# A change to a kernel

A Trainium2 kernel in raw Bass. Each change is traced through the code before it is run; then its result is given, and at the end why.

## The inputs

From the reference program:

~~~python
D_MODEL = 1024
BATCH = 1
SEQ = 512
DEPTH = 4
N_MIXERS = 3
EXPAND = 2
D_INNER = EXPAND * D_MODEL
CONF_KERNEL = 31
SHORT_KERNEL = 3
FOX_HEADS = 16
FOX_HEAD_DIM = D_INNER // FOX_HEADS
Q_BLOCK = 128
NORM_EPS = 1e-6
N_A = (DEPTH + 2) // 3
N_B = (DEPTH + 1) // 3
N_C = DEPTH // 3
DEPTH_2 = 1
HEAD_DIM = 64
N_HEADS_A = 8
N_IDX_HEADS = 8
IDX_DIM = 32
TOPK_TOKENS = 256
N_HEADS_B = 8
N_KV_GROUPS_B = 2
HEADS_PER_GROUP = N_HEADS_B // N_KV_GROUPS_B
CMP_BLOCK = 32
CMP_STRIDE = 16
CMP_HIDDEN = 128
SLC_BLOCK = 64
N_SLC_BLOCKS = 16
WINDOW = 512
FORCED_SCORE = 1.0e4
N_BUCKETS = 32
MAX_DISTANCE = 128
D_FF = 4 * D_MODEL
Q_BLOCK_A = 128
Q_BLOCK_B = 64
EPS = 1e-6
W_QA = N_HEADS_A * HEAD_DIM
W_KA = HEAD_DIM
W_VA = HEAD_DIM
W_QI = N_IDX_HEADS * IDX_DIM
W_KI = IDX_DIM
W_WI = N_IDX_HEADS
W_QB = N_HEADS_B * HEAD_DIM
W_KVB = 6 * N_KV_GROUPS_B * HEAD_DIM
W_GB = 3 * N_HEADS_B
W_GATE = 2 * D_MODEL
_drawn_inputs = setup_inputs
def setup_inputs(seed=0):
    out = dict(first_inputs(seed))
    for name, value in second_inputs(seed + 1).items():
        if name != "x":
            out[name + "_2"] = value
    return out
def setup_inputs(seed=0):
    import zlib
    import numpy as np
    out = dict(_drawn_inputs(seed))
    spreads = {}
    factors = {'a_conv_b': 3.935,
     'a_ln_b': 7.112,
     'b_q_norm': 3.692,
     'b_k_norm': 4.119,
     'norm_mix_2': 5.909,
     'cmp_pe_k_2': 8.0,
     'cmp_pe_v_2': 4.081,
     'norm_mlp_2': 3.504,
     'norm_final_2': 2.719}
    for name, (base, spread) in spreads.items():
        noise = np.random.default_rng([zlib.crc32(name.encode()), seed]).standard_normal(out[name].shape)
        drawn = base * np.exp(spread * noise) if base else spread * noise
        out[name] = __import__('jax').numpy.asarray(drawn.astype(out[name].dtype))
    for name, factor in factors.items():
        out[name] = (out[name] * factor).astype(out[name].dtype)
    return out
~~~

## The kernel

This version passes the check below. Parts that the changes do not touch are left out, as marked.

~~~python
from contextlib import ExitStack
import numpy as np
import concourse.bass as bass
from concourse import mybir
ALU = mybir.AluOpType
ACT = mybir.ActivationFunctionType
F32 = mybir.dt.float32
F32R = mybir.dt.float32r
P = 128
T = 512
NB = T // P
D = 1024
KD = D // P
E = 2048
# ... lines 15 to 18 left out
PAD = TAPS - 1
# ... lines 20 to 22 left out
NDIST = T + P
# ... lines 24 to 31 left out
class Queue:
    def __init__(self, sem):
        self.sem, self.n, self.ops, self.seen = sem, 0, [], {}
    def wait(self, *waits):
        for sem, value in flat(waits):
            if self.seen.get(sem, 0) < value:
                self.seen[sem] = value
                self.ops.append((None, sem, value))
    def do(self, fn, *waits):
        self.wait(*waits)
        self.n += 1
        self.ops.append((fn, self.sem, 1))
        return (self.sem, self.n)
# ... lines 45 to 47 left out
    def dma(self, out, in_, line, *waits):
        self.wait(*waits)
        line.n += 16
        self.ops.append((lambda e: e.dma_start(out, in_), line.sem, 16))
        return (line.sem, line.n)
# ... lines 53 to 65 left out
        self.t, self.free = t, []
# ... lines 67 to 70 left out
def build_program(nc, x, a_norm, a_w_in, a_conv_w, a_conv_b, a_ln_g, a_ln_b, a_w_out, b_norm,
# ... lines 72 to 75 left out
    with ctx:
        def sb(name, cols, dt=F32):
# ... lines 78 to 80 left out
        def line(name):
            return Line(sem(name))
        X = sb("X", KD * T)
        WR = sb("WR", 2 * 2048)
        HH = sb("HH", 8 * T, F32R)
        HL = sb("HL", 8 * T, F32R)
        WH = sb("WH", 2 * 2048, F32R)
        WL = sb("WL", 2 * 2048, F32R)
# ... lines 89 to 91 left out
        ident = sb("ident", P)
# ... lines 93 to 97 left out
        CW = sb("CW", 2 * 496)
        SM = sb("SM", 512)
        HT = sb("HT", 2 * T)
        SQ = sb("SQ", 2 * T)
        DG = sb("DG", 2 * T)
        AR = sb("AR", 21500)
        banks = [Bank(ctx.enter_context(nc.psum_tensor(f"ps{i}", [P, T], F32))) for i in range(8)]
        pe, dve, act, pool, sp = (Queue(sem(f"s_{n}")) for n in ("pe", "dve", "act", "pool", "sp"))
        l_ld = line("l_ld")
        l_w = [line("l_w0"), line("l_w1")]
        l_b = line("l_b")
        l_b2 = line("l_b2")
        l_out = line("l_out")
        l_m = [line(f"l_m{i}") for i in range(4)]
        def t3(ap, a):
            return ap.rearrange("p (a b) -> p a b", a=a)
        def xs(k):
            return X[:, k * T:(k + 1) * T]
        def ar(o, n=T):
            return AR[:, o:o + n]
        small_at = [0]
        def small(n):
            if small_at[0] + n > 512:
                small_at[0] = 0
            o = small_at[0]
            small_at[0] += n
            return SM[:, o:o + n]
        def mms(group, *waits):
            pe.wait(*waits)
            for n, (o, l, r, st, sp_) in enumerate(group):
                fn = lambda e, o=o, l=l, r=r, st=st, sp_=sp_: e.matmul(
                    o, l, r, start=st, stop=sp_, skip_group_check=True)
                if n == len(group) - 1:
                    return pe.do(fn)
                pe.quiet(fn)
        def transposes(group, *waits):
            pe.wait(*waits)
            for n, (o, i, idn) in enumerate(group):
                fn = lambda e, o=o, i=i, idn=idn: e.transpose(o, i, idn)
                if n == len(group) - 1:
                    return pe.do(fn)
                pe.quiet(fn)
        def activ(o, i, f, *waits, **kw):
            return act.do(lambda e: e.activation(o, i, f, **kw), *waits)
        def copy_a(o, i, *waits, **kw):
            return activ(o, i, ACT.Copy, *waits, **kw)
        def tt(q, o, a, b, op, *waits):
            return q.do(lambda e: e.tensor_tensor(o, a, b, op), *waits)
        def ts(q, o, a, s1, s2, op0, op1, *waits):
            if op1 is None:
                return q.do(lambda e: e.tensor_scalar(o, a, s1, None, op0), *waits)
            return q.do(lambda e: e.tensor_scalar(o, a, s1, s2, op0, op1), *waits)
        def stt(o, a, s, b, op0, op1, *waits):
            return dve.do(lambda e: e.scalar_tensor_tensor(o, a, s, b, op0, op1), *waits)
        def copy_v(o, i, *waits):
            return dve.do(lambda e: e.tensor_copy(o, i), *waits)
        def copy_p(o, i, *waits):
            return pool.do(lambda e: e.tensor_copy(o, i), *waits)
        specs = []
        def cols(w, *runs):
            specs.append(("in", w, runs))
# ... lines 159 to 164 left out
        def layer_a_chunks(j):
            for i in range(KE):
                cols(a_w_in[j], (i * P, P), (E + i * P, P))
            for i in range(KE // 2):
                cols(a_w_in[j], (2 * E + 256 * i, 256))
# ... lines 170 to 172 left out
        cols(b_w_in[0], (4 * E, 16))
        for i in range(KE // 2):
            cols(b_w_in[0], (3 * E + 256 * i, 256))
        for h in range(16):
            if h % 4 == 0:
                deep(b_w_in[0], 2 * E + h * P, 0)
                deep(b_w_in[0], 2 * E + h * P, 4)
            cols(b_w_in[0], (h * P, P), (E + h * P, P))
        for k in range(0, KE, 2):
            rows(b_w_out[0], k)
        for i in range(KE):
            cols(c_w_in[0], (2 * E + i * P, P), (i * P, P))
            cols(c_w_in[0], (E + i * P, P), (3 * E + i * P, P))
        for k in range(0, KE, 2):
            rows(c_w_out[0], k)
# ... lines 188 to 200 stand in the diff
        for i in range(8):
            cols(w2in, (2240 + 256 * i, 256))
        for quad in range(2):
            wide(w_branch_a[0], 512 * quad)
            wide(w_branch_b[0], 512 * quad)
        for k in range(0, KD, 2):
            rows(w_out[0], k)
        for i in range(16):
            cols(w_mlp_in[0], (256 * i, 256))
# ... lines 210 to 212 left out
        at = [0]
        def halves(kind, tile, i, width):
            t = tile[:, (i % 2) * 2048:(i % 2 + 1) * 2048]
            if kind == "in":
                t = t.rearrange("p (k c) -> p k c", k=8)
                if width <= 128:
                    return [t[:, :, 0:width]]
                return [t[:, :, 0:128], t[:, :, 128:width]]
            t = t.rearrange("p (k c) -> p k c", k=2 if kind == "out" else 4)
            if kind == "out":
# ... lines 223 to 226 left out
        def load(i):
            if i >= len(specs):
                return
            kind, w, what = specs[i]
# ... lines 231 to 233 left out
            c.width = 256
            if kind == "in":
                dst = slot.rearrange("p (k c) -> p k c", k=8)
                src = w.rearrange("(k p) n -> p k n", p=P)
                o = 0
                for c0, n in what:
                    c.landed = sp.dma(dst[:, :, o:o + n], src[:, :, c0:c0 + n], l_w[i % 2], before)
                    o += n
                c.width = o
            elif kind == "out":
                src = w.rearrange("(k p) n -> p k n", p=P)[:, what:what + 2, :]
                c.landed = sp.dma(slot.rearrange("p (k c) -> p k c", k=2), src, l_w[i % 2], before)
            else:
                c0, k0 = what if kind == "deep" else (what, 0)
                src = w.rearrange("(k p) n -> p k n", p=P)[:, k0:k0 + 4, c0:c0 + 512]
                c.landed = sp.dma(slot.rearrange("p (k c) -> p k c", k=4), src, l_w[i % 2], before)
        def split(i):
            if i >= len(specs):
                return
            c, kind = chunks[i], specs[i][0]
# ... lines 254 to 259 stand in the diff
                b = tt(pool, l, r, h, ALU.subtract, a, last)
                c.ready.append([a, b])
            c.taken = [a, b]
            load(i + 2)
        def next_chunk():
            i = at[0]
            at[0] += 1
            if i == 0:
                split(0)
            split(i + 1)
            return chunks[i]
        ready_h = [None] * 8
        def hs(tile, k, sl=slice(0, T)):
            return tile[:, k * T + sl.start:k * T + sl.stop]
        def gemm(c, half, o, *waits):
            group = []
            for k in range(8):
                for n, (w, h) in enumerate(((c.hi, HH), (c.hi, HL), (c.lo, HH))):
                    group.append((o, w[half][:, k, :], hs(h, k), k == 0 and n == 0, k == 7 and n == 2))
            pe.wait(c.ready[half], *waits)
# ... lines 280 to 292 stand in the diff
            if use_ln:
                t1 = activ(s, v, ACT.Ln, t0)
                t2 = activ(y, s, ACT.Exp, t1, scale=-0.5)
            else:
                t1 = activ(s, v, ACT.Sqrt, t0)
                t2 = dve.do(lambda e: e.reciprocal(y, s), t1)
            t3_ = tt(dve, a, y, v, ALU.mult, t2)
            t4 = tt(dve, b, a, y, ALU.mult, t3_)
            t5 = ts(dve, c, b, -0.5, 1.5, ALU.mult, ALU.add, t4)
            return r, tt(dve, r, y, c, ALU.mult, t5), t0
# ... lines 303 to 310 left out
        def column_sums(o, tile, first, last, *waits):
            return mms([(o[:, tb:tb + 1], tile[:, tb * P:(tb + 1) * P], ones[:, 0:1], first and tb == 0, last)
                        for tb in range(NB)], *waits)
        def diagonal(col, ready):
# ... lines 315 to 320 left out
        def spread(diag, o, *waits):
            i, dg, made = diag
            dg_free[i] = mms([(o, ones[:, :], dg, True, True)], made, *waits)
# ... lines 324 to 332 left out
        def normalise(g):
            st, bc = banks[6], banks[7]
            r, t, read = mean_square(st)
# ... lines 336 to 347 left out
        def project(nk, tile):
            slot_free = [h_free[0]] * 8
            c = None
            for k in range(nk):
                src, made = tile(k)
# ... lines 353 to 357 left out
                for n in range(8):
                    sl = slice(n * P, (n + 1) * P)
# ... lines 360 to 375 left out
        g1 = pool.do(lambda e: e.affine_select(out=ident[:, :], in_=ident[:, :], compare_op=ALU.not_equal, fill=1.0,
                                               base=0, pattern=[[-1, P]], channel_multiplier=1), g0)
        g2 = pool.do(lambda e: e.affine_select(out=SM0, in_=SM0, compare_op=ALU.is_ge, fill=NEG,
                                               base=0, pattern=[[-1, P]], channel_multiplier=1), g0)
# ... lines 380 to 414 left out
        table = ar(5400, 16)
# ... lines 416 to 430 left out
        b.free = [v2]
# ... lines 432 to 438 left out
        b1, b2 = banks[4], banks[6]
# ... lines 440 to 442 left out
        t1 = copy_v(gd[0:16, 0:T], b1[0:16, :], t)
        t2 = copy_v(gd[0:16, T:NDIST], b2[0:16, 0:P], t)
        b1.free, b2.free = [t1], [t2]
        scratch = nc.dram_tensor("bias_by_distance", (16, NDIST), F32).ap()
        bias_out = pool.dma(scratch, gd[0:16, :], l_b, t2)
        pool.wait(bias_out)
        VQ = sb("VQ", 1)
        bq_t = ts(dve, VQ[:, :], va["q_norm"], P ** -0.5, None, ALU.mult, None, v1)
        def layer_a(j):
# ... lines 452 to 531 left out
            def pump(n):
                while n > 0 and work:
                    try:
                        next(work[0])
                        n -= 1
                    except StopIteration:
                        work.pop(0)
            def statistics(behind):
                while stats["n"] < KE - behind and conv_done[min(stats["n"] + behind, KE - 1)] is not None:
# ... lines 541 to 543 left out
                    first = sums.free if i == 0 else None
# ... lines 545 to 561 left out
            for i in range(KE):
                c = next_chunk()
                bv, bg = banks[2 * (i % 2)], banks[2 * (i % 2) + 1]
# ... lines 565 to 604 left out
            r, t, read = rsqrt_small(var, NB, 1.0 / E, False, q)
            b0, b1 = banks[0], banks[1]
            q = tt(dve, mr, mu, r, ALU.mult, t, qm)
            t0 = spread(diagonal(r, t), b0[:, :], b0.free)
            t1 = spread(diagonal(mr, q), b1[:, :], b1.free)
# ... lines 610 to 621 left out
        LP = {}
        lp_free = {}
        def softmax_rows(key, logits, bias, n, at_, made, bank):
            p = LP["tiles"][at_][:, 0:n]
# ... lines 626 to 631 left out
        def layer_b():
            normalise(va["b_norm"])
            o = 0
            def take(n):
                nonlocal o
                o += n
                return ar(o - n, n)
            Z = [take(T) for _ in range(KE)]
            V = [take(NB * T) for _ in range(2)]
            PT = [take(1280) for _ in range(2)]
            LP["tiles"] = [take((i + 1) * P) for i in range(NB)]
            lp_free.clear()
            RAW = [take(T) for _ in range(2)]
            QN = [take(T) for _ in range(2)]
            KN = [take(T) for _ in range(2)]
            CB = [take(T) for _ in range(2)]
            NEGC = take(T)
            SELH = take(2 * P)
            LF = take(64)
            FB = take(16)
            tri = RAW[0]
            fb = pool.dma(FB, bass.AP(b_f_bias.tensor, 0, [[0, P], [1, 16]]), l_b2, h_free[0])
            g = pool.do(lambda e: e.memset(tri, 1.0), h_free[0])
            tri_ready = pool.do(lambda e: e.affine_select(out=tri[:, 0:P], in_=tri[:, 0:P], compare_op=ALU.is_ge,
                                                          fill=0.0, base=0, pattern=[[1, P]],
                                                          channel_multiplier=-1), g)
# ... lines 658 to 664 stand in the diff
                t1 = tt(dve, f[:, tb * 16:(tb + 1) * 16], b[:, tb * 16:(tb + 1) * 16], FB, ALU.add, t, fb)
            b.free = [t1]
            t2 = activ(ab, f, ACT.Abs, t1)
            t2 = activ(ex, ab, ACT.Exp, t2, scale=-1.0)
            t2 = activ(ab, ex, ACT.Ln, t2, bias=1.0)
            t3_ = ts(dve, mn, f, 0.0, None, ALU.min, None, t1)
            t4 = tt(dve, LF, mn, ab, ALU.subtract, t2, t3_)
            raw_free = [None, None]
            z_ready = [None] * KE
            for i in range(KE // 2):
                c = next_chunk()
                for half in range(2):
                    n = 2 * i + half
                    b = banks[n % 4]
                    t = gemm(c, half, b[:, :], b.free)
                    z_ready[n] = activ(Z[n], b[:, :], ACT.Silu, t)
                    b.free = [z_ready[n]]
                c.used = t
                if i == 1:
                    b = banks[6]
                    t = mms([(b[0:16, tb * P:T], LF[:, tb * 16:(tb + 1) * 16], tri[:, 0:T - tb * P],
                              tb == 0, tb == NB - 1) for tb in range(NB)], t4, tri_ready, b.free)
                    negc = copy_a(NEGC[0:16, :], b[0:16, :], t, scale=-1.0)
# ... lines 688 to 694 left out
            def values(h):
                s = (h // 4) % 2
                for part_ in range(2):
                    c = next_chunk()
                    for tb in range(NB):
                        b = banks[tb]
                        sl = slice(tb * P, (tb + 1) * P)
                        group = []
                        for kk in range(4):
                            k = 4 * part_ + kk
                            wh, wl = c.hi[kk // 2][:, kk % 2, :], c.lo[kk // 2][:, kk % 2, :]
# ... lines 706 to 728 left out
            def statistics(h):
# ... lines 730 to 735 left out
                rs, t, read = rsqrt_small(b[:, 0:8], 8, 1.0 / P, True, t)
# ... lines 737 to 778 left out
            def turn(h, i):
# ... lines 780 to 786 left out
                dst = PT[s][:, off[i]:off[i] + n]
# ... lines 788 to 834 left out
        def layer_c():
# ... lines 836 to 838 left out
            cs = [ar(o + i * T) for i in range(2)]
# ... lines 840 to 844 left out
            for i in range(KE):
# ... lines 846 to 848 left out
                b0, b1, b2, b3 = banks[4 * s:4 * s + 4]
                t0 = gemm(c, 0, b0[:, :], b0.free)
# ... lines 851 to 868 left out
        def second():
            normalise(va["norm_mix"])
            o = 0
            def take(n):
                nonlocal o
                o += n
                return ar(o - n, n)
            B = take(8 * T)
            QA = [take(T) for _ in range(4)]
            QB = [take(T) for _ in range(4)]
            KA = take(T)
            KS = [take(T) for _ in range(2)]
            KW = [take(T) for _ in range(2)]
            VAA = take(NB * 64)
            VS = take(NB * P)
            VW = take(NB * P)
            S = take(1280)
            PC = take(NB * 256)
            PCT = take(2 * T)
            CK = take(64)
            CV = take(P)
# ... lines 890 to 981 stand in the diff
            b = banks[2]
            t = gemm(c, 0, b[:, :], b.free)
            ka = copy_a(KA, b[:, :], t, done1)
# ... lines 985 to 1010 stand in the diff
                for h in range(8):
                    b = banks[4 + h % 4]
# ... lines 1013 to 1032 stand in the diff
                for rnd in range(16):
                    mt = {}
                    for i in (1, 2, 3):
                        n = (i + 1) * P
                        acc = S[:, off[i]:off[i] + n]
                        m = m8[i][rnd % 2]
                        mt[i] = dve.do(lambda e, m=m, acc=acc: e.max(m, acc), tok[i])
                        yield
                    for i in (1, 2, 3):
                        n = (i + 1) * P
                        acc = S[:, off[i]:off[i] + n]
                        m = m8[i][rnd % 2]
                        tok[i] = dve.do(lambda e, m=m, acc=acc: e.match_replace(acc, m, acc, -3.4e38), mt[i])
                        yield
                for i in (1, 2, 3):
                    n = (i + 1) * P
                    mr = MR[:, off[i]:off[i] + n]
                    mr_ready[i] = ts(dve, mr, S[:, off[i]:off[i] + n], -3.3e38, NEG, ALU.is_gt, ALU.mult, tok[i])
                    yield
            mr_ready = [None] * NB
            work = [best()]
            def pump(n):
                while n > 0 and work:
                    try:
                        next(work[0])
# ... lines 1058 to 1063 stand in the diff
                for half in range(2):
                    b = banks[half]
# ... lines 1066 to 1116 stand in the diff
                last = c0 - 16 * (ncmp - 1)
                bias = B3[:, :, last:c0 + 1:16][:, :, ::-1]
# ... lines 1119 to 1125 stand in the diff
                q = ts(dve, mx, mx, -1e29, None, ALU.max, None, q)
                q = tt(dve, pc, pc, mx.unsqueeze(2).broadcast_to([P, 8, ncmp]), ALU.subtract, q)
                q = activ(pc, pc, ACT.Exp, q)
                q = dve.do(lambda e, sm=sm, pc=pc: e.tensor_reduce(sm, pc, mybir.AxisListType.X, ALU.add), q)
# ... lines 1130 to 1144 stand in the diff
                u.p = []
                for i in range(NB):
                    n = (i + 1) * P
                    b = banks[4 + i % 2]
                    masked = u.masked and i > 0
                    group = [(b[:, 0:n], u.q[:, i * P:(i + 1) * P], u.k[:, 0:n], True, not masked)]
                    if masked:
                        group.append((b[:, 0:n], identr[:, :], MR[:, off[i]:off[i] + n], False, True))
                    t = mms(group, u.ready, mr_ready[i] if masked else None, idx_done, b.free)
                    bias = u.bias[:, 0:n][:, ::-1]
                    u.p.append(softmax_rows(i, b[:, 0:n], bias, n, u.at + i, [t, u.table], b))
                    u.read = b.free
                    pump(3)
                rinv = small(4)
                r = dve.do(lambda e: e.reciprocal(rinv, u.sums), [x[1] for x in u.p])
                if u.gate is not None:
                    r = tt(dve, rinv, rinv, u.gate, ALU.mult, r, g_ready)
                u.pn = [ts(pool, p, p, rinv[:, i:i + 1], None, ALU.mult, None, r) for i, (p, _) in enumerate(u.p)]
            pt_free = [None]
            def unit_weigh(u):
                ev = []
                def turn(i):
                    n = (i + 1) * P
                    b = banks[6 + i % 2]
                    t = transposes([(b[:, k * P:(k + 1) * P], u.p[i][0][:, k * P:(k + 1) * P], ident[:, :])
                                    for k in range(i + 1)], u.pn[i], b.free)
                    lp_free[u.at + i] = t
                    e = copy_a(PT[:, off[i]:off[i] + n], b[:, 0:n], t, pt_free[0])
                    b.free = [e]
                    ev.append(e)
                def pv(i):
                    ot = u.o[u.row:u.row + 64, i * P:(i + 1) * P]
                    group = []
                    if u.compressed:
                        r = 32 * (u.h % 4)
                        g = u.h // 4
                        group.append((ot, CV[r:r + 32, g * 64:(g + 1) * 64],
                                      PCT[r:r + 32, g * T + i * P:g * T + (i + 1) * P], i == 0, False))
                    for k in range(i + 1):
                        group.append((ot, u.v(k), PT[:, off[i] + k * P:off[i] + (k + 1) * P],
                                      u.first and i == 0 and k == 0 and not u.compressed, k == i))
                    return mms(group, ev[i], u.v_ready, cv, pct_ready, u.o.free if u.first else None)
                turn(0)
                turn(1)
                pv(0)
                turn(2)
                pv(1)
                turn(3)
                pv(2)
                t = pv(3)
                pt_free[0] = t
                if u.last:
                    u.out_ready = copy_v(u.dst, u.o[u.row:u.row + 64, :], t)
                    u.o.free = [u.out_ready]
            G3 = G.rearrange("p (b k) -> p k b", b=NB)
            units = []
            for h in range(8):
                for br in range(2):
                    u = Chunk()
                    u.h, u.row, g = h, 64 * (h % 2), h // 4
                    u.q = QB[h // 2][u.row:u.row + 64, :]
                    u.k = (KS, KW)[br][g][u.row:u.row + 64, :]
                    u.bias, u.table, u.masked = B[:, h * T:(h + 1) * T], b_ready, False
                    u.ready = [qb_ready, kk]
                    u.gate = G3[:, 8 * (br + 1) + h, :]
                    u.compressed, u.first, u.last = br == 0, br == 0, br == 1
                    u.v = lambda k, br=br, g=g: (VS, VW)[br][:, k * P + g * 64:k * P + (g + 1) * 64]
                    u.v_ready = [vs_ready, vw_ready]
                    u.o = banks[h % 2]
                    u.dst = QB[h // 2][u.row:u.row + 64, :]
                    units.append(u)
            for h in range(8):
                u = Chunk()
                u.h, u.row = h, 64 * (h % 2)
                u.q = QA[h // 2][u.row:u.row + 64, :]
                u.k = KA[u.row:u.row + 64, :]
                u.bias, u.masked = B[:, h * T:(h + 1) * T], True
                u.ready, u.gate = [qa_ready, ka], None
                u.compressed, u.first, u.last = False, True, True
                u.v = lambda k: VAA[:, k * 64:(k + 1) * 64]
                u.v_ready = [va_ready]
# ... lines 1226 to 1242 stand in the diff
            o = 16 * T
            GT = [take(T) for _ in range(16)]
            mix = [B[:, n * T:(n + 1) * T] for n in range(8)]
            over = [ob_ready, oa_ready, t_last]
            gt_ready = []
            for i in range(8):
                c = next_chunk()
                for half in range(2):
                    n = 2 * i + half
                    b = banks[n % 4]
                    t = gemm(c, half, b[:, :], b.free)
                    gt_ready.append(activ(GT[n], b[:, :], ACT.Sigmoid, t, over))
                    b.free = [gt_ready[-1]]
                c.used = t
            parts = []
            for br, (Q, ready) in enumerate(((QA, oa_ready), (QB, ob_ready))):
                for k in range(4):
                    s = br * 4 + k
                    a = copy_a(hs(HH, s), Q[k], ready, t)
                    parts.append([a, tt(dve if k % 2 else pool, hs(HL, s), Q[k], hs(HH, s), ALU.subtract, a, t)])
            mix_ready = [None] * 8
            for quad in range(2):
                for br in range(2):
                    c = next_chunk()
                    for n in range(4):
                        b = banks[4 * br + n]
                        half, cc = n // 2, (n % 2) * P
                        group = []
                        for k in range(4):
                            s = br * 4 + k
                            wh, wl = c.hi[half][:, k, cc:cc + P], c.lo[half][:, k, cc:cc + P]
# ... lines 1274 to 1304 left out
        def finish():
            r, t, read = mean_square(banks[6])
# ... lines 1307 to 1335 left out
        def _(eng):
            sp.play(eng)
        @block.tensor
        def _(eng):
            pe.play(eng)
        @block.vector
        def _(eng):
            dve.play(eng)
        @block.scalar
        def _(eng):
            act.play(eng)
        @block.gpsimd
        def _(eng):
# ... lines 1349 to 1353 left out
def kernel(**inputs):
# ... lines 1355 to 1358 left out
    for name in _INS:
        a = np.ascontiguousarray(inputs[name])
        arrays[f"in_{name}"] = a
        args.append(nc.dram_tensor(f"in_{name}", a.shape, mybir.dt.from_np(a.dtype), kind="ExternalInput").ap())
    onehot = np.zeros((33, NDIST), np.float32)
    ends = BUCKET_AT[1:] + [NDIST]
    for n, (first, end) in enumerate(zip(BUCKET_AT, ends)):
# ... lines 1366 to 1368 left out
    args.append(nc.dram_tensor("in_onehot", onehot.shape, mybir.dt.float32, kind="ExternalInput").ap())
    args.append(nc.dram_tensor("out_y", (1, T, D), mybir.dt.float32, kind="ExternalOutput").ap())
# ... lines 1371 to 1373 left out
~~~

## The check

Each version is built for the chip and then run in the instruction-level simulator with its race detector on. The run must end, and the outputs must be finite and agree with the reference within bounds. A version can fail by a data race, a semaphore race, a deadlock, NaN or inf, wrong values, a read of memory that it has not written, or a refusal by the build. The simulator fills memory that was never written with NaN and refuses most reads of bytes that still belong to an earlier tile.

## Change 1, to the kernel above

~~~diff
--- before.py
+++ after.py
@@ -188,13 +188,13 @@
         layer_a_chunks(1)
         w2in = w_in[0]
         KV = 1448
-        cols(w2in, (KV, 256))
         cols(w2in, (640, 256))
         cols(w2in, (512, 64), (512, 64), (896, 32), (896, 32), (896, 32), (896, 32))
         cols(w2in, (KV + 384, 128), (576, 64), (928, 8))
+        cols(w2in, (KV, 256))
+        cols(w2in, (KV + 256, 128), (KV + 512, 128))
         cols(w2in, (936, 256))
         cols(w2in, (936 + 256, 256))
-        cols(w2in, (KV + 256, 128), (KV + 512, 128))
         cols(w2in, (KV + 640, 152))
         cols(w2in, (0, 256))
         cols(w2in, (256, 256))
@@ -254,6 +254,9 @@
             last = chunks[i - 2].used if i >= 2 else []
             raw = halves(kind, WR, i, c.width)
             c.hi, c.lo = halves(kind, WH, i, c.width), halves(kind, WL, i, c.width)
+            if kind == "in":
+                c.whole = [t[:, (i % 2) * 2048:(i % 2 + 1) * 2048].rearrange("p (k c) -> p k c", k=8)[:, :, 0:c.width]
+                           for t in (WH, WL)]
             c.ready = []
             for r, h, l in zip(raw, c.hi, c.lo):
                 a = copy_a(h, r, c.landed, last)
@@ -280,13 +283,14 @@
             for k in range(8):
                 last = mms(group[3 * k:3 * k + 3], ready_h[k])
             return last
-        def gemm_tokens(c, half, tb, o, *waits):
+        def gemm_tokens(c, tb, o, *waits):
             group = []
             sl = slice(tb * P, (tb + 1) * P)
+            wh, wl = c.whole
             for k in range(8):
-                for n, (h, w) in enumerate(((HH, c.hi), (HL, c.hi), (HH, c.lo))):
-                    group.append((o, hs(h, k, sl), w[half][:, k, :], k == 0 and n == 0, k == 7 and n == 2))
-            return mms(group, c.ready[half], ready_h, *waits)
+                for n, (h, w) in enumerate(((HH, wh), (HH, wl), (HL, wh))):
+                    group.append((o, hs(h, k, sl), w[:, k, :], k == 0 and n == 0, k == 7 and n == 2))
+            return mms(group, c.ready, ready_h, *waits)
         def rsqrt_small(src, n, scale, use_ln, *waits):
             v, s, y, a, b, c, r = (small(n) for _ in range(7))
             t0 = ts(dve, v, src, scale, EPS, ALU.mult, ALU.add, *waits)
@@ -658,7 +662,7 @@
             c = next_chunk()
             b = banks[5]
             for tb in range(NB):
-                t = gemm_tokens(c, 0, tb, b[:, tb * 16:(tb + 1) * 16], b.free)
+                t = gemm_tokens(c, tb, b[:, tb * 16:(tb + 1) * 16], b.free)
             c.used = t
             f, ab, ex, mn = take(64), take(64), take(64), take(64)
             for tb in range(NB):
@@ -890,92 +894,40 @@
             W2K, W2V = take(128), take(64)
             WI = take(NB * 8)
             G = take(NB * 24)
-            G4 = take(NB * 24)
             HK = take(64)
             HV = take(256)
             PEK = take(64)
             M8 = take(64)
             base = o
             PT = take(1280)
-            LP["tiles"] = [take((i % 4 + 1) * P) for i in range(8)]
+            LP["tiles"] = [take((i % 4 + 1) * P) for i in range(12)]
             lp_free.clear()
-            top = o
-            o = base
-            W1 = take(4096)
-            pes = take(128)
             o = base
             QI = [take(T) for _ in range(2)]
             KI = take(T)
             RL = [take(T) for _ in range(2)]
-            KC, VC = S[:, 0:T], S[:, T:2 * T]
+            pes = [take(P) for _ in range(2)]
+            W1 = [B[:, i * 2048:(i + 1) * 2048] for i in range(2)]
+            KC, VC = PC, PCT
             off = [0, 128, 384, 768]
             done1 = [h_free[0], x_ready]
-            def table_load(h0, *waits):
-                src = bass.AP(scratch.tensor, h0 * NDIST, [[1, P], [NDIST, 8], [1, T]])
-                return pool.dma(t3(B, 8), src, l_b, bias_out, *waits)
-            b_ready = table_load(8, done1)
-            def hidden_in(w1, pe_, ln, *waits):
-                src = w1[0].rearrange("(l d) n -> d l n", d=64)
-                w3 = W1.rearrange("p (l n) -> p l n", l=32)
-                pool.dma(w3[0:64, :, :], src, ln, *waits)
-                pool.dma(w3[64:128, :, :], src, ln)
-                return pool.dma(pes[0:32, 0:64], pe_[0], ln)
-            w_k = hidden_in(w1_k, pe_k, l_m[1], done1)
-            pool.dma(W2K[:, 0:64], w2_k[0], l_m[2])
-            pool.dma(W2K[:, 64:128], w2_k[0], l_m[2])
-            w2_ready = pool.dma(W2V, w2_v[0], l_m[2])
-            c = next_chunk()
-            t0 = gemm(c, 0, banks[0][:, :], banks[0].free)
-            kc = copy_v(KC, banks[0][:, :], t0)
-            banks[0].free = [kc]
-            c.used = t1 = gemm(c, 1, banks[1][:, :], banks[1].free)
-            vc = copy_v(VC, banks[1][:, :], t1)
-            banks[1].free = [vc]
-            hz = [pool.do(lambda e: e.memset(HK, 0.0), done1), pool.do(lambda e: e.memset(HV, 0.0), done1),
-                  pool.do(lambda e: e.memset(PC, 0.0), done1)]
-            def compress(src, src_ready, w_ready, dst):
-                b = banks[4]
-                w3 = W1.rearrange("p (l n) -> p l n", l=32)
-                t = transposes([(b[0:64, 64:96], pes[0:32, 0:64], ident[0:32, 0:32])], w_ready, b.free)
-                e = copy_v(PEK[0:64, 0:32], b[0:64, 64:96], t)
-                b2 = banks[5]
-                t = mms([(b2[:, 0:1], w3[0:64, l, :], PEK[0:64, l:l + 1], l == 0, l == 31) for l in range(32)],
-                        e, b2.free)
-                cst = small(1)
-                cs = copy_v(cst, b2[:, 0:1], t)
-                b2.free = [cs]
-                b.free = [e]
-                ge = []
-                t = []
-                bg = [b, banks[6]]
-                for g in range(2):
-                    sl = slice(64 * g, 64 * g + 64)
-                    t.append(mms([(bg[g][:, 0:31], w3[sl, l, :], src[sl, l:l + 481:16], l == 0, l == 31)
-                                  for l in range(32)], src_ready, bg[g].free))
-                for g in range(2):
-                    for d_ in dst[g]:
-                        ge.append(activ(d_, bg[g][:, 0:31], ACT.Gelu_apprx_tanh, t[g], cs, hz, bias=cst))
-                    bg[g].free = ge[-1:]
-                return ge, t
-            gk, t = compress(KC, kc, w_k, [[HK[:, 0:31]], [HK[:, 32:63]]])
-            w_v = hidden_in(w1_v, pe_v, l_m[3], t)
-            b = banks[5]
-            t = mms([(b[:, 0:64], W2K, HK, True, True)], gk, w2_ready, b.free)
-            ck = copy_v(CK, b[:, 0:64], t)
-            b.free = [ck]
-            gv, comp = compress(VC, vc, w_v, [[HV[:, g * 128 + r * 32:g * 128 + r * 32 + 31] for r in range(4)]
-                                              for g in range(2)])
-            b = banks[5]
-            t = mms([(b[:, g * 64:(g + 1) * 64], HV[:, g * 128:(g + 1) * 128], W2V, g == 0, True) for g in range(2)],
-                    gv, w2_ready, b.free)
-            cv = copy_v(CV, b[:, 0:128], t)
-            b.free = [cv]
+            def table_load(h0, first, n, ln, *waits):
+                src = bass.AP(scratch.tensor, (h0 + first) * NDIST, [[1, P], [NDIST, n], [1, T]])
+                return pool.dma(t3(B, 8)[:, first:first + n, :], src, ln, bias_out, *waits)
+            w_ready = []
+            for n, (w1_, pe_) in enumerate(((w1_k, pe_k), (w1_v, pe_v))):
+                pool.dma(t3(W1[n], 16), w1_[0].rearrange("(l p) n -> p l n", p=P), l_m[1 + n], done1)
+                w_ready.append(pool.dma(pes[n][0:16, :], pe_[0].rearrange("(l e) d -> l (e d)", e=2), l_m[1 + n]))
+            pool.dma(W2K[:, 0:64], w2_k[0], l_m[3])
+            pool.dma(W2K[:, 64:128], w2_k[0], l_m[3])
+            w2_ready = pool.dma(W2V, w2_v[0], l_m[3])
+            hz = [pool.do(lambda e: e.memset(HK, 0.0), done1), pool.do(lambda e: e.memset(HV, 0.0), done1)]
             c = next_chunk()
             qi = []
             for half in range(2):
                 b = banks[half]
                 t = gemm(c, half, b[:, :], b.free)
-                qi.append(copy_a(QI[half], b[:, :], t, comp, gv))
+                qi.append(copy_a(QI[half], b[:, :], t, done1))
                 b.free = [qi[-1]]
             c.used = t
             c = next_chunk()
@@ -985,26 +937,41 @@
             b.free = [ka]
             b = banks[3]
             c.used = t = gemm(c, 1, b[:, :], b.free)
-            ki = copy_a(KI, b[:, :], t, comp, gv)
+            ki = copy_a(KI, b[:, :], t, done1)
             b.free = [ki]
             c = next_chunk()
-            b = banks[0]
-            for tb in range(NB):
-                t = gemm_tokens(c, 0, tb, b[:, tb * P:(tb + 1) * P], b.free)
-            vs_ready = copy_v(VS, b[:, :], t)
-            b.free = [vs_ready]
-            b = banks[1]
-            for tb in range(NB):
-                t = gemm_tokens(c, 1, tb, b[:, tb * 72:(tb + 1) * 72], b.free)
+            vs_ready, va_ready, wi = [], [], []
+            for pair in range(2):
+                b = banks[pair]
+                for tb in (2 * pair, 2 * pair + 1):
+                    t = gemm_tokens(c, tb, b[:, (tb % 2) * 200:(tb % 2 + 1) * 200], b.free)
+                bv = b[:, 0:400].rearrange("p (b c) -> p b c", b=2)
+                two = slice(2 * pair, 2 * pair + 2)
+                vs_ready.append(copy_v(t3(VS, NB)[:, two, :], bv[:, :, 0:128], t, done1))
+                va_ready.append(copy_v(t3(VAA, NB)[:, two, :], bv[:, :, 128:192], t))
+                wi.append(ts(dve, t3(WI, NB)[:, two, :], bv[:, :, 192:200], 8 ** -0.5 * 32 ** -0.5, None,
+                             ALU.mult, None, t))
+                b.free = wi[-1:]
             c.used = t
-            bv = b[:, 0:288].rearrange("p (b c) -> p b c", b=NB)
-            va_ready = copy_v(t3(VAA, NB), bv[:, :, 0:64], t)
-            wi = ts(dve, t3(WI, NB), bv[:, :, 64:72], 8 ** -0.5 * 32 ** -0.5, None, ALU.mult, None, t)
-            b.free = [wi]
+            c = next_chunk()
+            kv_ready = []
+            for half, dst in enumerate((KC, VC)):
+                b = banks[2 + half]
+                t = gemm(c, half, b[:, :], b.free)
+                e = []
+                for g in range(2):
+                    rows_ = slice(64 * g, 64 * g + 64)
+                    q = copy_a if half else copy_v
+                    e.append(q(dst[0:64, g * T:(g + 1) * T], b[rows_, :], t, done1))
+                    e.append(q(dst[64:128, g * T:(g + 1) * T - 1], b[rows_, 1:T], t, done1))
+                kv_ready.append(e)
+                b.free = e
+            c.used = t
             rl_free = [None, None]
             s_ready = [None] * NB
-            n_rl = 0
-            for i in range(NB):
+            n_rl = [0]
+            idx_done = []
+            def index(i):
                 n = (i + 1) * P
                 acc = S[:, off[i]:off[i] + n]
                 q = None
@@ -1013,20 +980,22 @@
                     pp = 32 * (h % 4)
                     t = mms([(b[:, 0:n], QI[h // 4][pp:pp + 32, i * P:(i + 1) * P], KI[pp:pp + 32, 0:n], True, True)],
                             qi, ki, b.free)
-                    s = n_rl % 2
-                    n_rl += 1
+                    s = n_rl[0] % 2
+                    n_rl[0] += 1
                     r = activ(RL[s][:, 0:n], b[:, 0:n], ACT.Relu, t, rl_free[s])
                     b.free = [r]
                     wcol = WI[:, i * 8 + h:i * 8 + h + 1]
                     if h == 0:
-                        q = ts(dve, acc, RL[s][:, 0:n], wcol, None, ALU.mult, None, r, wi, comp)
+                        q = ts(dve, acc, RL[s][:, 0:n], wcol, None, ALU.mult, None, r, wi, done1)
                     else:
                         q = stt(acc, RL[s][:, 0:n], wcol, acc, ALU.mult, ALU.add, r, q)
                     rl_free[s] = q
                 s_ready[i] = pool.do(lambda e, a=acc[:, i * P:n]: e.affine_select(
                     out=a, in_=a, compare_op=ALU.is_ge, fill=-3e38, base=0, pattern=[[-1, P]],
                     channel_multiplier=1), q)
-            idx_done = [t, q, r]
+                idx_done[:] = [t, q, r]
+            index(0)
+            index(1)
             def best():
                 m8 = {i: [M8[:, 16 * i:16 * i + 8], M8[:, 16 * i + 8:16 * i + 16]] for i in (1, 2, 3)}
                 tok = {i: s_ready[i] for i in (1, 2, 3)}
@@ -1058,6 +1027,17 @@
                         n -= 1
                     except StopIteration:
                         work.pop(0)
+            kk = []
+            c = next_chunk()
+            for half, K in enumerate((KS, KW)):
+                b = banks[2 + half]
+                t = gemm(c, half, b[:, :], b.free)
+                e = [copy_a(K[0][0:64, :], b[0:64, :], t, done1), copy_a(K[1][64:128, :], b[64:128, :], t, done1),
+                     copy_v(K[0][64:128, :], b[0:64, :], t, done1), copy_v(K[1][0:64, :], b[64:128, :], t, done1)]
+                kk.append(e)
+                b.free = e
+            c.used = t
+            index(2)
             qb_ready = []
             for j in range(2):
                 c = next_chunk()
@@ -1066,51 +1046,64 @@
                     t = gemm(c, half, b[:, :], b.free)
                     qb_ready.append(copy_a(QB[2 * j + half], b[:, :], t, done1, scale=0.125))
                     b.free = [qb_ready[-1]]
-                    pump(5)
                 c.used = t
-            kk = []
+                if j == 0:
+                    index(3)
+            pump(6)
             c = next_chunk()
-            for half, K in enumerate((KS, KW)):
-                b = banks[2 + half]
-                t = gemm(c, half, b[:, :], b.free)
-                e = [copy_a(K[0][0:64, :], b[0:64, :], t, done1), copy_a(K[1][64:128, :], b[64:128, :], t, done1),
-                     copy_a(K[0][64:128, :], b[0:64, :], t, done1), copy_a(K[1][0:64, :], b[64:128, :], t, done1)]
-                kk.append(e)
-                b.free = e
-                pump(5)
+            vw_ready, g_ready = [], []
+            for pair in range(2):
+                b = banks[2 + pair]
+                for tb in (2 * pair, 2 * pair + 1):
+                    t = gemm_tokens(c, tb, b[:, (tb % 2) * 152:(tb % 2 + 1) * 152], b.free)
+                bv = b[:, 0:304].rearrange("p (b c) -> p b c", b=2)
+                two = slice(2 * pair, 2 * pair + 2)
+                vw_ready.append(copy_a(t3(VW, NB)[:, two, :], bv[:, :, 0:128], t, done1))
+                g_ready.append(activ(t3(G, NB)[:, two, :], bv[:, :, 128:152], ACT.Sigmoid, t, done1))
+                b.free = g_ready[-1:]
             c.used = t
-            c = next_chunk()
-            b = banks[0]
-            for tb in range(NB):
-                t = gemm_tokens(c, 0, tb, b[:, tb * P:(tb + 1) * P], b.free)
-            vw_ready = copy_v(VW, b[:, :], t, done1)
-            b.free = [vw_ready]
-            b = banks[1]
-            for tb in range(NB):
-                t = gemm_tokens(c, 1, tb, b[:, tb * 24:(tb + 1) * 24], b.free)
-            c.used = t
-            g_ready = activ(G, b[:, 0:96], ACT.Sigmoid, t, done1)
-            b.free = [g_ready]
-            qa_ready = []
-            for j in range(2):
-                c = next_chunk()
-                for half in range(2):
-                    b = banks[2 + half]
-                    t = gemm(c, half, b[:, :], b.free)
-                    qa_ready.append(copy_a(QA[2 * j + half], b[:, :], t, done1, scale=0.125))
-                    b.free = [qa_ready[-1]]
-                    pump(5)
-                c.used = t
+            def compress(n, src, dst):
+                b, b2 = banks[4], banks[5]
+                w3 = t3(W1[n], 16)
+                t = transposes([(b[:, 64:80], pes[n][0:16, :], ident[0:16, 0:16])], w_ready[n], b.free)
+                e = copy_v(PEK[:, 16 * n:16 * n + 16], b[:, 64:80], t)
+                b.free = [e]
+                src3 = t3(src, 2)
+                t1 = mms([(b[:, 0:62], w3[:, l, :], src3[:, :, 2 * l:2 * l + 481:16], l == 0, l == 15)
+                          for l in range(16)], kv_ready[n], b.free)
+                t = mms([(b2[:, 0:1], w3[:, l, :], PEK[:, 16 * n + l:16 * n + l + 1], l == 0, l == 15)
+                         for l in range(16)], e, b2.free)
+                cst = small(1)
+                cs = copy_v(cst, b2[:, 0:1], t)
+                b2.free = [cs]
+                ge = [activ(d_, b[:, g * 31:g * 31 + 31], ACT.Gelu_apprx_tanh, t1, cs, hz, bias=cst)
+                      for g in range(2) for d_ in dst[g]]
+                b.free = ge[-1:]
+                return ge, t
+            gk, t = compress(0, KC, [[HK[:, 0:31]], [HK[:, 32:63]]])
+            gv, comp = compress(1, VC, [[HV[:, g * 128 + r * 32:g * 128 + r * 32 + 31] for r in range(4)]
+                                        for g in range(2)])
+            b_ready = table_load(8, 0, 8, l_b, comp)
+            hp = pool.do(lambda e: e.memset(PC, 0.0), comp)
+            b = banks[6]
+            t = mms([(b[:, 0:64], W2K, HK, True, True)], gk, w2_ready, b.free)
+            ck = copy_v(CK, b[:, 0:64], t)
+            b.free = [ck]
+            b = banks[7]
+            t = mms([(b[:, g * 64:(g + 1) * 64], HV[:, g * 128:(g + 1) * 128], W2V, g == 0, True) for g in range(2)],
+                    gv, w2_ready, b.free)
+            cv = copy_v(CV, b[:, 0:128], t)
+            b.free = [cv]
             B3 = t3(B, 8)
             pct_ready = []
-            for i in range(NB):
+            pc_ready = [None] * NB
+            def compressed(i):
                 ncmp = 8 * i + 7
                 for h in range(8):
                     pp = 64 * (h % 2)
                     g = h // 4
                     b = banks[4 + 2 * (i % 2) + h % 2]
-                    t = mms([(b[:, (h // 2) * 32:(h // 2) * 32 + ncmp],
-                              QB[h // 2][pp:pp + 64, i * P:(i + 1) * P],
+                    t = mms([(b[:, (h // 2) * 32:(h // 2) * 32 + ncmp], QB[h // 2][pp:pp + 64, i * P:(i + 1) * P],
                               CK[pp:pp + 64, g * 32:g * 32 + ncmp], True, True)], qb_ready, ck, b.free)
                 pc = PC[:, i * 256:(i + 1) * 256].rearrange("p (h c) -> p h c", h=8)[:, :, 0:ncmp]
                 c0 = 128 * i + 96
@@ -1119,7 +1112,7 @@
                 for half in range(2):
                     b = banks[4 + 2 * (i % 2) + half]
                     bl = b[:, 0:128].rearrange("p (h c) -> p h c", h=4)[:, :, 0:ncmp]
-                    q = tt(dve, pc[:, half::2, :], bl, bias[:, half::2, :], ALU.add, t, b_ready, hz)
+                    q = tt(dve, pc[:, half::2, :], bl, bias[:, half::2, :], ALU.add, t, b_ready, hp)
                     b.free = [q]
                 mx, sm, rv = small(8), small(8), small(8)
                 q = dve.do(lambda e, mx=mx, pc=pc: e.tensor_reduce(mx, pc, mybir.AxisListType.X, ALU.max), q)
@@ -1130,15 +1123,31 @@
                 q = ts(dve, sm, sm, 1e-30, None, ALU.max, None, q)
                 q = dve.do(lambda e, rv=rv, sm=sm: e.reciprocal(rv, sm), q)
                 q = tt(dve, rv, rv, G[:, i * 24:i * 24 + 8], ALU.mult, q, g_ready)
-                q = tt(dve, pc, pc, rv.unsqueeze(2).broadcast_to([P, 8, ncmp]), ALU.mult, q)
+                pc_ready[i] = tt(dve, pc, pc, rv.unsqueeze(2).broadcast_to([P, 8, ncmp]), ALU.mult, q)
+            def turned(i):
                 b = banks[2 + i % 2]
                 t = transposes([(b[:, g * P:(g + 1) * P], PC[:, i * 256 + g * P:i * 256 + (g + 1) * P], ident[:, :])
-                                for g in range(2)], q, b.free)
+                                for g in range(2)], pc_ready[i], b.free)
                 e = copy_a(PCT.rearrange("p (g t) -> p g t", g=2)[:, :, i * P:(i + 1) * P],
-                           b[:, 0:256].rearrange("p (g t) -> p g t", g=2), t, done1)
+                           b[:, 0:256].rearrange("p (g t) -> p g t", g=2), t, comp)
                 b.free = [e]
                 pct_ready.append(e)
-                pump(4)
+            qa_ready = []
+            for j in range(2):
+                c = next_chunk()
+                for half in range(2):
+                    b = banks[half]
+                    t = gemm(c, half, b[:, :], b.free)
+                    qa_ready.append(copy_a(QA[2 * j + half], b[:, :], t, done1, scale=0.125))
+                    b.free = [qa_ready[-1]]
+                    if half == 0:
+                        if j:
+                            turned(0)
+                            turned(1)
+                        compressed(2 * j)
+                        compressed(2 * j + 1)
+                c.used = t
+                pump(6)
             def unit_scores(u):
                 u.sums = small(4)
                 LP["sums"] = [u.sums[:, i:i + 1] for i in range(4)]
@@ -1226,17 +1235,22 @@
                 u.o = banks[h % 2]
                 u.dst = QA[h // 2][u.row:u.row + 64, :]
                 units.append(u)
-            for n in range(len(units) + 1):
+            for n in range(len(units) + 2):
+                if n == 1:
+                    turned(2)
+                    turned(3)
+                if n == 8:
+                    a_table = [table_load(0, 0, 4, l_b2, units[7].read, pct_ready)]
                 if n == 16:
+                    a_table.append(table_load(0, 4, 4, l_m[0], units[15].read, pct_ready))
                     pump(10 ** 6)
-                    a_table = table_load(0, units[15].read, pct_ready, b_ready)
                 if n < len(units):
-                    units[n].at = 4 * (n % 2)
+                    units[n].at = 4 * (n % 3)
                     if n >= 16:
-                        units[n].table = a_table
+                        units[n].table = a_table[(n - 16) // 4]
                     unit_scores(units[n])
-                if n >= 1:
-                    unit_weigh(units[n - 1])
+                if n >= 2:
+                    unit_weigh(units[n - 2])
             t_last = pt_free[0]
             ob_ready = [units[2 * h + 1].out_ready for h in range(8)]
             oa_ready = [units[16 + h].out_ready for h in range(8)]
~~~

### Trace

1. Hunks in order.
 - Specs: the KV pair moves after the VS/VA/WI chunk, and the KS/KW chunk moves before QB.
 - `split`: adds `c.whole`, unsplit views of WH/WL.
 - `gemm_tokens`: drops `half`; one matmul spans the whole chunk width.
 - Layer B: call site only.
 - `second`: G4 removed; 12 LP tiles; W1 laid over B, KC/VC over PC/PCT, pes over the LP area; `table_load` takes a head range and a line; loads use l_m[1..3].
 - Projections: VS/VAA/WI in banks 0/1, KC/VC in 2/3, `index(i)` in 4-7.
 - KS/KW: copies split between ACT and DVE, banks 2/3.
 - VW/G per pair; `compress` with 128-row contraction in banks 4/5; CK/CV in 6/7.
 - `compressed`/`turned` separated; QA in banks 0/1.
 - Unit loop: weigh lags by two; A table loaded in halves on l_b2 and l_m[0].

2. Chunk order. The specs now run 640, K/KI, VS+VA+WI, KV, KS+KW, 936, 1192, KV+640, 0, 256. The code calls `next_chunk()` for QI, KA/KI, VS, KC/VC, KS/KW, QB twice, VW/G, QA twice. They match one for one.

3. `c.whole`. Widths are 200 = 128+64+8 and 152 = 128+24. The view is `k=8` over 2048, so 256 per k, the layout `halves` uses. `return mms(group, c.ready, ready_h, *waits)` waits for both halves' splits. Layer B's width 16 gives a single ready pair. Pair columns reach 400 and 304, under 512. Each start clears bits only after the other block's group has ended, so no open sum is lost.

4. Space, in columns. B 4096, QA+QB 4096 (8192), KA 512 (8704), KS+KW 2048 (10752), VAA 256, VS 512, VW 512 (12032), S 1280 (13312), PC 1024, PCT 1024 (15360), CK+CV 192 (15552), W2 192, WI 32, G 96 (15872), HK 64, HV 256, PEK 64, M8 64: base 16320. PT makes 17600, and 3·1280 LP tiles make 21440, below 21500. The overlay QI, KI, RL, pes ends at 19136.

5. Do LP tiles overwrite live KI, RL or pes? `unit_scores` waits `idx_done`, filled by `idx_done[:] = [t, q, r]` with the last PE, DVE and ACT tokens of `index(3)`. The softmax follows that matmul. The pes transposes come earlier on PE, whose matmuls complete in order. No overlap in time remains.

6. Compression arithmetic. `"(l p) n -> p l n"` puts weight row 128l+p at p = 64e+d, token offset 2l+e. `dst[64:128, ...T-1]` holds the sequence shifted by one. For l=0 the columns are 0..480; l=7: 14..494; l=15: 30..510. Column 511 of the upper half, never written, is not read. pes transposed gives [128,16] in the same order. The moving operand is [128,2,31], 62 values for `b[:, 0:62]`; no refusal is shown for a two-level free pattern.

7. Does reuse of W1, PC and PCT race? Pool loads W1 after `done1`. `comp` is the last PE event of the second `compress`, so both W1 halves and KC/VC have been read. `table_load(8, 0, 8, l_b, comp)`, the memset `hp` and the PCT copy with `comp` all wait on it. `compressed` adds into PC with `b_ready, hp`. In `compress`, DVE's PEK copy ends before PE writes bank 4 again through `b.free = [e]`, and Gelu waits `t1, cs, hz`.

8. Pool stall. Pool waits for `comp` after the next chunk's split has been queued in `next_chunk()`. `comp` needs w_ready, kv_ready and DVE copies, all with earlier Pool work only. At n=8 Pool waits `units[7].read`, a DVE result whose score inputs come from earlier PE, ACT and DVE work. There is no cycle.

9. KS/KW copies. `copy_a(K[0][0:64, :], b[0:64, :], t, done1)` and `copy_v(K[0][64:128, :], b[0:64, :], t, done1)` both wait only for `t`, so ACT and DVE may read the same bank and quadrants together. The Trainium skill's PSUM page counts even ScalarE-read against VectorE-read as PSUM_COLLISION on the chip. The destinations are disjoint, no byte changes during the reads, and `b.free = e` carries all four tokens to the next PE write. So there is no conflicting write, but the hardware hazard is real; whether the simulator's detector reports two reads is not shown. Other new multi-read banks use one engine: VS/VAA/WI on DVE, KC on DVE, VC on ACT, VW/G on ACT.

10. `best()`. The generator body first runs at `pump(6)` after `index(3)`, so `tok` reads filled `s_ready` entries. `pump(10 ** 6)` precedes `unit_scores(units[16])`, so `mr_ready` is set.

11. Unit pipeline. n=0: tiles 0-3. n=1: `turned(2)` and `turned(3)`, banks 2/3, tiles 4-7. n=2: tiles 8-11, then unit 0 is weighed with all four `pct_ready` entries. n=3 returns to tiles 0-3, released through `lp_free[u.at + i] = t` by unit 0's weighing. The last trip n=25 weighs unit 23. At n=8 heads 0-3 are replaced after unit 7's read; units 0-7 are exactly those heads. At n=16 heads 4-7 follow unit 15. `a_table[(n - 16) // 4]` picks 0 for units 16-19 and 1 for 20-23.

12. Semaphores. l_m[1] and l_m[2] each take two DMAs and l_m[3] three, and consumers wait for the final total. l_b2 and l_m[0] each take one new load here. Their other uses are partly left out; the printed l_b2 use in layer B is waited on by DVE's `fb`.

13. Banks 0/1 for `u.o` wait `u.o.free`, left by the QA copies; bank 4 in `compressed` waits the Gelu token. `small` grows by little, and rinv does not live longer under the added lag.

14. Weighing. No unwritten read, unordered overwrite, wait cycle or wrong index follows from the printed lines. The riskiest access is step 9's paired ACT/DVE reading of one bank, which becomes a data-race failure if the detector treats two reads as a bank conflict; otherwise `b.free = e` closes it against the next write. The riskiest buffer reuse, W1 over B, is closed by `comp` in `table_load`. The forecast is a pass, with B as the main alternative.

Verdict before the run: it passes the check (chance of passing: 62 in 100).

### Result

The version failed with a data race.

~~~text
PsumBankConflict: PSUM bank conflict (core 0): Activation READ(ps2) and the earlier DVE READ(ps2) both use PSUM bank 2, partitions 0-31, and nothing orders them: the earlier instruction is DVE instruction #1608 and engine Activation is only synchronized with DVE instructions through #1605.
Prior Instruction I-17472 : DVE TensorCopy wait:S[s_pe]>=2718 out=[dt.float32@AR_set+1384704:[[21500, 64], [1, 512]]] in=[dt.float32@ps2_set:[[512, 64], [1, 512]]]  update:S[s_dve]++1
Current Instruction I-20604 : ACT Activation wait:S[s_pe]>=2718 out=[dt.float32@AR_set+8704:[[21500, 64], [1, 512]]] in=[dt.float32@ps2_set:[[512, 64], [1, 512]], 0, 1, 0] func=ActivationFunctionType.Copy  update:S[s_act]++1
~~~

## Trying a fix

Step 9 found this fault. DVE instruction #1608, writing `K[0][64:128, :]`, and the Activation both read ps2; Activation is synchronized with DVE only through #1605. A repair needs one reader engine per bank: KS on ACT, KW on DVE keeps the split and also mends bank 3.

~~~diff
--- before.py
+++ after.py
@@ -1033,6 +1033,7 @@
                 b = banks[2 + half]
                 t = gemm(c, half, b[:, :], b.free)
-                e = [copy_a(K[0][0:64, :], b[0:64, :], t, done1), copy_a(K[1][64:128, :], b[64:128, :], t, done1),
-                     copy_v(K[0][64:128, :], b[0:64, :], t, done1), copy_v(K[1][0:64, :], b[64:128, :], t, done1)]
+                q = copy_v if half else copy_a
+                e = [q(K[0][0:64, :], b[0:64, :], t, done1), q(K[1][64:128, :], b[64:128, :], t, done1),
+                     q(K[0][64:128, :], b[0:64, :], t, done1), q(K[1][0:64, :], b[64:128, :], t, done1)]
                 kk.append(e)
                 b.free = e
~~~

Bank 2 is now read by ACT alone and bank 3 by DVE alone; `b.free = e` still holds back the next PE write, and `kk` still carries all eight tokens to the score matmuls. The patch adds no space and no instruction. The remaining risk is a second fault that this one hid in the later compression, table reloads or three-unit pipeline, where left-out lines such as `softmax_rows` matter; a pass is more likely than not. Chance of passing: 77 in 100.

The patched version stopped with an error in the simulator.

~~~text
RuntimeError: Attempt to update semaphore #111 l_m0 in software dma but it must start at 0 and instead its value is 16
~~~

### A second try, on top of the first

The bank conflict is gone, and a second fault that it hid now shows. The message says that l_m0 must be 0 when a software DMA first updates it, but it holds 16. The change put the second half of the A table on `l_m[0]` through `pool.dma`; one earlier increment of 16, likely from a left-out load on another queue, already stands there. The version before used only `l_m[1]` to `l_m[3]` in `second`. A repair needs a line that Pool has carried from zero. `l_b` is one: `bias_out`, then `b_ready`, come from Pool, and the earlier version put its whole A table there behind `b_ready`. `l_b2` holds the first half and would need a wait for it. Waiting on `b_ready` orders the new increment after the counted ones.

~~~diff
--- before.py
+++ after.py
@@ -1244,5 +1244,5 @@
                     a_table = [table_load(0, 0, 4, l_b2, units[7].read, pct_ready)]
                 if n == 16:
-                    a_table.append(table_load(0, 4, 4, l_m[0], units[15].read, pct_ready))
+                    a_table.append(table_load(0, 4, 4, l_b, units[15].read, pct_ready, b_ready))
                     pump(10 ** 6)
                 if n < len(units):
~~~

The third load on `l_b` repeats the order of the passing version: scratch, first table, then A table after `b_ready`. Units 20 to 23 wait for its new total, units 16 to 19 still wait on `l_b2`. `b_ready` landed before `units[15].read`, so Pool's added wait makes no cycle. The message arose at the second half's load, so most earlier work has probably run; a race or wrong value in the last units remains possible. Chance of passing: 83 in 100.

The patched version passed the check.

The pass confirms that both messages are gone; the second patch was not run without the first, nor the patched version on a chip. It cures both faults: banks 2 and 3 each have one reading engine for these copies, and `l_b` is a line Pool already carried. Each bank's split between engines is given up. "A repair needs a line that Pool has carried from zero" is too narrow: a fresh line also starts at 0. "A repair needs one reader engine per bank" is too strict: a wait between the ACT and the DVE copies of one bank would also order them. What the second try calls the third load on `l_b` is the third printed DMA there, since `bias_out` is a store. Where l_m0's 16 came from stays a guess at left-out lines.

## Why change 1 failed

The deciding rule comes from the first message and agrees with the PSUM page of the Trainium skill: two engines on one bank and the same partitions need an order, reads included. Before the change all four copies were `copy_a`, so ACT's own queue kept them apart.

The second rule comes from the simulator's second message: a semaphore that a software DMA takes up has to start at 0. Before the change both tables went through `l_b`, which Pool had used since `bias_out`.

A chip is at risk from the first fault: the PSUM page reports overlapping ScalarE and VectorE reads of one bank and quadrant raising PSUM_COLLISION on 20 of 20 executes, mostly with wrong data. This kernel on a chip: not run.

The trace in hindsight. Step 9 found the exact pair, cited the right page and called the hardware hazard real, then set it against a weaker test: "The destinations are disjoint, no byte changes during the reads". That is an address-based test, while the page keys the hazard to bank and quadrant. The step left open whether the checker reports two reads; it does.

Step 14 named the data-race failure only as a condition and otherwise fell back on `b.free = e`. That line only holds back the next PE write to the bank; it puts nothing between the ACT and DVE copies, which share only `t` and `done1`. Seeing `copy_a` and `copy_v` on the same `b[0:64, :]` with identical waits was enough to forecast a failure.

Step 12 passed over the second fault. It noted that other uses of `l_m[0]` are partly left out, but did not ask whether the line still stood at 0 when Pool first took it up. The printed lines could not settle that; they did show that the change moved the A table off `l_b`, which Pool already carried, and put its second half on `l_m[0]`. Step 4's sum holds on recount.

To carry over. When a change splits copies out of one PSUM bank and quadrant between ScalarE and VectorE, look for a wait between the two engines, because reads of the same bank and quadrant conflict even with disjoint destinations. A list of free tokens for the next writer does not supply that order. When a change moves a software DMA to another semaphore, check that the semaphore was at 0 when a software DMA first took it up; it may have risen since through software DMAs, as `l_b` had.
